# A change to a kernel

A Trainium2 kernel in raw Bass. Each change is traced through the code before it is run; then its result is given, and at the end why.

## The inputs

From the reference program:

~~~python
D_MODEL = 1024
BATCH = 1
SEQ = 512
DEPTH = 1
CHUNK = 64
Q_BLOCK = 128
FOX_HEADS = 8
FOX_HEAD_DIM = 64
FOX_WIDTH = FOX_HEADS * FOX_HEAD_DIM
DIFF_HEADS = 4
DIFF_HALF_DIM = 64
DIFF_HEAD_DIM = 2 * DIFF_HALF_DIM
DIFF_WIDTH = DIFF_HEADS * DIFF_HEAD_DIM
MIX_WIDTH = FOX_WIDTH + DIFF_WIDTH
IN_COLS = 3 * FOX_WIDTH + FOX_HEADS + 3 * DIFF_WIDTH
PEER_HEADS = 8
PEER_N_KEYS = 128
PEER_N_EXPERTS = PEER_N_KEYS * PEER_N_KEYS
PEER_HALF_DIM = 128
PEER_QUERY_DIM = 2 * PEER_HALF_DIM
PEER_TOPK = 16
PEER_TOKEN_BLOCK = 128
RMS_EPS = 1e-6
kernel_name = "hybrid_fox_diffattn_peer_block"
_drawn_inputs = setup_inputs
def setup_inputs(seed: int = 0) -> dict:
    key = jax.random.key(seed)
    ks = jax.random.split(key, 17)
    f32 = jnp.float32
    n = lambda k, shape, sc: jax.random.normal(k, shape, f32) * sc
    return {
        "x": n(ks[0], (BATCH, SEQ, D_MODEL), 1.0),
        "norm1_g": 1.0 + n(ks[1], (DEPTH, D_MODEL), 0.02),
        "w_in": n(ks[2], (DEPTH, D_MODEL, IN_COLS), D_MODEL ** -0.5),
        "b_f": 2.5 + n(ks[3], (DEPTH, FOX_HEADS), 0.5),
        "lambda_q1": n(ks[4], (DEPTH, DIFF_HALF_DIM), 0.1),
        "lambda_k1": n(ks[5], (DEPTH, DIFF_HALF_DIM), 0.1),
        "lambda_q2": n(ks[6], (DEPTH, DIFF_HALF_DIM), 0.1),
        "lambda_k2": n(ks[7], (DEPTH, DIFF_HALF_DIM), 0.1),
        "subln_g": 1.0 + n(ks[8], (DEPTH, DIFF_HEAD_DIM), 0.02),
        "w_out": n(ks[9], (DEPTH, MIX_WIDTH, D_MODEL), MIX_WIDTH ** -0.5),
        "norm2_g": 1.0 + n(ks[10], (DEPTH, D_MODEL), 0.02),
        "peer_w_q": n(ks[11], (DEPTH, D_MODEL, PEER_HEADS * PEER_QUERY_DIM), D_MODEL ** -0.5),
        "peer_sub_keys": n(ks[12], (DEPTH, PEER_HEADS, 2, PEER_N_KEYS, PEER_HALF_DIM), PEER_HALF_DIM ** -0.5),
        "peer_u": n(ks[13], (DEPTH, PEER_N_EXPERTS, D_MODEL), D_MODEL ** -0.5),
        "peer_v": n(ks[14], (DEPTH, PEER_N_EXPERTS, D_MODEL), 0.5),
        "final_g": 1.0 + n(ks[15], (D_MODEL,), 0.02),
    }
def setup_inputs(seed=0):
    import zlib
    import numpy as np
    out = dict(_drawn_inputs(seed))
    spreads = {}
    factors = {}
    for name, (base, spread) in spreads.items():
        noise = np.random.default_rng([zlib.crc32(name.encode()), seed]).standard_normal(out[name].shape)
        drawn = base * np.exp(spread * noise) if base else spread * noise
        out[name] = __import__('jax').numpy.asarray(drawn.astype(out[name].dtype))
    for name, factor in factors.items():
        out[name] = (out[name] * factor).astype(out[name].dtype)
    return out
~~~

## The kernel

This version passes the check below. Parts that the changes do not touch are left out, as marked.

~~~python
import math
from contextlib import ExitStack
import concourse.bass as bass
from concourse import mybir
F32 = mybir.dt.float32
I32 = mybir.dt.int32
U32 = mybir.dt.uint32
ALU = mybir.AluOpType
ACT = mybir.ActivationFunctionType
AX = mybir.AxisListType.X
P = 128
HALF_BANK = 256
BANK = 512
EPS = 1e-6
BIG = 1e30
HUGE = 3e38
LAMBDA_INIT = 0.8 - 0.6 * math.exp(-0.3 * 0)
GROUPS = [[0], [1, 2, 3]]
SEQ_TILES = 4
HOST_HEADS = 7
SHARE_ATTEND = [1.5, 2.2, 3.3, 4.4]
SHARE_ROWS = (3.6, 3.6)
SHARE_COLS = (1.0, 2.2)
EARLY_HEADS = 3
TURN_LAG, VALUES_LAG = 3, 4
JOINS = 3
COLS = 4
U_RING = 4
V_RING = 4
W_RING = 2
EARLY_PLACES = 6
EARLY_SLABS = 18
FORE_PLACES = 4
WARM_UPS = 12
S_RING = 6
LATE_HEADS = 4
LATE_EVERY = 5
BEHIND = 2
FOX = 512
def weight_slabs(w_in, w_out, peer_w_q, heads):
    def rows(a):
        return a.reshape(-1, P, a.shape[1]).transpose(1, 0, 2).reshape(P, -1)
    starts = [base + c for base in (0, FOX, 2 * FOX, 3 * FOX + heads, 4 * FOX + heads, 5 * FOX + heads)
              for c in range(0, FOX, HALF_BANK)]
    d = w_out.shape[0]
    return ([rows(w_in[:, c:c + HALF_BANK]) for c in starts]
            + [rows(w_out[r:r + BANK, c:c + BANK]) for r in range(0, d, BANK) for c in range(0, d, BANK)]
            + [rows(peer_w_q[:, c:c + HALF_BANK]) for c in range(0, peer_w_q.shape[1], HALF_BANK)]
            + [rows(w_in[:, 3 * FOX:3 * FOX + heads])])
def build(nc, x, x_cols, gain_cols, first_halves, slabs, f_cols, b_f, lambda_q1, lambda_k1, lambda_q2, lambda_k2, subln_g,
          norm2_g, sub_cols, peer_u, peer_v, peer_uv, final_g, out):
    _, SEQ, D = x.shape
    KC = D // P
    FH = b_f.shape[1]
    HD = lambda_q1.shape[1]
    DH = subln_g.shape[1]
    NDH = D // 2 // DH
    FW = FH * HD
    TILES = SEQ // P
    K1 = P
    PH = sub_cols.shape[1] // (2 * P)
    TOPK = 16
    SLAB = HALF_BANK
    CHUNK = 64
    slopes = [2.0 ** (-8.0 * (i + 1) / NDH) for i in range(NDH)]
    HEADS = TILES * PH
# ... lines 67 to 72 left out
    N_IN, N_OUT = len(in_kinds), (D // BANK) ** 2
    VALUE_SLABS = [s for s in range(len(in_kinds)) if in_kinds[s][0] == "vb"]
    ITEMS = FH + NDH
    MAPS = FH + 2 * NDH
    def maps_of(item):
        return [item] if item < FH else [FH + 2 * (item - FH), FH + 2 * (item - FH) + 1]
    def item_of(m):
        return m if m < FH else FH + (m - FH) // 2
    def items_of(half):
        return range(FH) if half == 0 else range(FH, ITEMS)
    def run_of(g, half):
        return [(t, it) for t in GROUPS[g] for it in items_of(half)]
    def steps_of(g, half):
        return len(run_of(g, half)) + VALUES_LAG
    def at_step(g, half, step):
        run = run_of(g, half)
        return run[step] if 0 <= step < len(run) else None
# ... lines 90 to 94 left out
    map_no = {tm: i for i, tm in enumerate(map_list)}
    def joined_no(t, item):
        return NDH * t + item - FH
    def parts_of(g, s):
        return list(range(len(GROUPS[g]))) if in_rows(g, s) else [0, 1]
    def turned(g, s):
        return len(GROUPS[g]) == 1 and in_kinds[s][0] not in ("va", "vb")
    def in_rows(g, s):
        return in_kinds[s][0] in ("va", "vb") or turned(g, s)
    def projections(g, lo, hi):
        ps = []
        for s in range(lo, hi):
            ps += [("project", g, s, q) for q in parts_of(g, s)]
            if s > 0 and turned(g, s - 1) and s > lo:
                ps += [("turn", g, s - 1)]
        assert not turned(g, hi - 1)
        return ps
# ... lines 112 to 126 left out
    def woven(a, b):
        def placed(ps):
            total, at, out = sum(share(p) for p in ps), 0.0, []
            for p in ps:
                at += share(p)
                out.append((at / total, p))
            return out
        return [p for _, p in sorted(placed(a) + placed(b), key=lambda x: x[0])]
# ... lines 135 to 145 left out
        def over(t, half):
            return len(items_of(half)) * (tiles.index(t) + 1) - 1 + VALUES_LAG
# ... lines 148 to 150 left out
            fox += [("selq", g, t + 1) for t in tiles[:-1] if s == FH * tiles.index(t) + 2]
# ... lines 152 to 189 left out
    GRP = TOPK // COLS
    SLOTS = HOST_HEADS * GRP
    GAPS = 2 * COLS + 1
# ... lines 193 to 195 left out
    AFTER = [[] for _ in range(SLOTS * GAPS)]
# ... lines 197 to 203 left out
    HOSTED_PIECES = BEFORE + [p for ps in AFTER for p in ps]
    g_late = len(GROUPS) - 1
    LATE_PE, LATE_ACT = {}, {}
    for e in range(LATE_HEADS):
        hd = PH - LATE_HEADS + e
        for step, p in ((0, ("query", g_late, 2 * hd)), (2, ("query", g_late, 2 * hd + 1)), (4, ("keys", g_late, hd))):
# ... lines 210 to 212 left out
    ORDER = HOSTED_PIECES + [LATE_PE[k] for k in sorted(LATE_PE)]
    MM = []
# ... lines 215 to 221 left out
        elif kind in ("forget", "lamrow", "query"):
# ... lines 223 to 242 left out
    MM_HOSTED = mm_no[("keys", PH - LATE_HEADS - 1, GROUPS[-1][-1])] + 1
# ... lines 244 to 248 left out
    def mm_done(name):
        return mm_no[name] + 1
    ON_SCALAR = ("factors", "project", "turn", "mixT", "hT", "query", "keys")
    with ExitStack() as ctx:
        def sb(name, shape, dt=F32):
            return ctx.enter_context(nc.sbuf_tensor(name, shape, dt))
        def sem(name):
            return ctx.enter_context(nc.semaphore(name))
# ... lines 257 to 261 left out
        store = sb("store", [P, PH * 2 * K1 + KC * max_n + KC * SEQ])
# ... lines 263 to 266 left out
        qT = store[:, q_at:k_at].rearrange("p (c n) -> p c n", c=KC)
        kv_t = store[:, k_at:k_at + KC * SEQ].rearrange("p (c n) -> p c n", c=KC)
# ... lines 269 to 279 left out
        mix_mem = sb("mix_mem", [P, 2 * D])
# ... lines 281 to 298 left out
        selq = mix_mem[:, D:D + FH * P].rearrange("p (a b n) -> p a b n", a=FH // 2, b=2)
        caug = sb("caug", [P, SEQ])
# ... lines 301 to 330 left out
        picked = sb("picked", [P, 2, TOPK])
        eidx = [sb(f"eidx{i}", [P, TOPK], I32) for i in range(3)]
        gneg = sb("gneg", [P, 1])
        gexp = sb("gexp", [P, 2, TOPK])
        gate_inv = sb("gate_inv", [P, 2])
        fin_inv = sb("fin_inv", [P, 1])
        gsum = sb("gsum", [P, 1])
        hid = sb("hid", [P, 2, TOPK])
        gel = sb("gel", [P, 2, TOPK])
        coef = sb("coef", [P, 2, TOPK])
        slab_mem = [m[:, k * KC * SLAB:(k + 1) * KC * SLAB]
                    for m in (w_ring[:, :, :, :].rearrange("p s c n -> p (s c n)"),
                              v_ring[:, :, :].rearrange("p a b -> p (a b)"),
                              u_ring[:, :, :].rearrange("p a b -> p (a b)")) for k in range(2)]
        assert len(slab_mem) == EARLY_PLACES
        slab_mem += [map_mem[:, k * KC * SLAB:(k + 1) * KC * SLAB] for k in range(2)]
        MAP_SLABS = [EARLY_SLABS + 2, EARLY_SLABS + 3]
        v_flat = v_all[:, :, :].rearrange("p a b -> p (a b)")
        w_flat = w_ring[:, :, :, :].rearrange("p s c n -> p (s c n)")
        ur_flat = u_ring[:, :, :].rearrange("p a b -> p (a b)")
        vr_flat = v_ring[:, :, :].rearrange("p a b -> p (a b)")
        def halves_of(m):
            return [m[:, k * 2 * D:(k + 1) * 2 * D] for k in range(2)]
        row_mem = [m for flat in (v_flat, map_mem) for m in halves_of(flat)]
        row_mem += [store[:, 0:PH * 2 * K1], mix_mem[:, :]]
        FREE_ROWS = len(row_mem)
        row_mem += [m for flat in (ur_flat, vr_flat) for m in halves_of(flat)]
        RING = len(row_mem)
        row_mem += [m for flat in (w_flat, act_mem) for m in halves_of(flat)]
        FULL_RING = len(row_mem)
        FULL_FROM = LATE_EVERY * LATE_HEADS * COLS + FULL_RING
        place_rows, places = {}, []
        for i in range((HEADS - HOST_HEADS) * TOPK):
            if i < FULL_FROM:
                place = i % RING
            elif i < FULL_FROM + FULL_RING - RING:
                place = RING + i - FULL_FROM
            else:
                place = places[i - FULL_RING]
            places.append(place)
            place_rows.setdefault(place, []).append(i)
        def bank(name):
            return ctx.enter_context(nc.psum_tensor(name, [P, BANK], F32))
        acc = [bank("acc0"), bank("acc1")]
        mm = [bank("mm0"), bank("mm1"), acc[0]]
        sc_b = [bank("sc0"), bank("sc1"), acc[1]]
        tr_b = bank("tr")
        o_b = bank("o")
        x_in = [sem(f"x_in{t}") for t in range(TILES)]
        consts_in = sem("consts_in")
        g1_in = sem("g1_in")
        xt_in = sem("xt_in")
# ... lines 383 to 397 left out
        mm_copied = sem("mm_copied")
# ... lines 399 to 404 left out
        selq_ready = sem("selq_ready")
        sc_full, sc_drained = sem("sc_full"), sem("sc_drained")
# ... lines 407 to 414 left out
        topk_step = sem("topk_step")
# ... lines 416 to 434 left out
        def bank_of(n):
            return (mm if n < MM_HOSTED else mm[0:2] + [sc_b[0]])[n % len(mm)]
        def emptied(name):
            scalar = name[0] in ON_SCALAR
            count = sum((u[0] in ON_SCALAR) == scalar for u in MM[:mm_no[name] + 1])
            return (mm_copied if scalar else mm_drained), count
        FORE_SLABS = slab_order.index((1, N_IN // 2 - 1)) + 1
# ... lines 442 to 449 left out
        def slab_place(n):
            earlier = [m for m in range(n) if slab_places[m] == slab_places[n]]
            return slab_places[n], earlier[-1] if earlier else -1
        def slab_count(n):
            return 1 + (slab_count(slab_place(n)[1]) if slab_place(n)[1] >= 0 else 0)
        def slab_view(n, sl):
            w = slab_mem[slab_place(n)[0]]
            if N_IN <= sl < N_IN + N_OUT:
                return w.rearrange("p (c n) -> p c n", n=BANK)
            return w.rearrange("p (c n) -> p c n", c=KC)
        HOSTED = HOST_HEADS * TOPK
        def row_place(n, c):
            i = TOPK * n + c - HOSTED
            return places[i], place_rows[places[i]].index(i) + 1
        def u_row(n, c):
            return row_mem[row_place(n, c)[0]][:, 0:D]
        def v_row(n, c):
            return row_mem[row_place(n, c)[0]][:, D:2 * D]
        def by_row(n, c):
            return GRP * n + GRP - 2 + c - (GRP - 2) * COLS + 1
        def group_at(k):
            return k // GRP, k // GRP % 2, k % GRP * COLS
        def pieces_in(n, grp, gap):
            return AFTER[(n * GRP + grp) * GAPS + gap]
        TK = 22
        TK_IDX = 21
        PARTS = 9
        UNITS = (TOPK << 8, 1 << 8)
        assert UNITS[1] >= K1
        FIN = 3
        assert PARTS == GAPS
        block = ctx.enter_context(nc.Block())
        @block.sync
        def _(sp):
            sp.dma_start(gain_c[:, :], gain_cols).then_inc(g1_in, 16)
            sp.dma_start(xs[:, :], x_cols[0]).then_inc(xt_in, 16)
            def load_slab(n):
                g, sl = slab_order[n]
                place, before = slab_place(n)
                if before >= 0:
                    sp.wait_ge(mm_full, slab_last_use[slab_order[before]] + 1)
                elif n in MAP_SLABS:
                    sp.wait_ge(pv_done, ITEMS)
                sp.dma_start(slab_mem[place], slabs[sl]).then_inc(slab_in[place], 16)
            mid = KC * SLAB // 2
            sp.dma_start(slab_mem[0][:, 0:mid], first_halves[0]).then_inc(first_slab, 16)
            sp.dma_start(slab_mem[0][:, mid:2 * mid], first_halves[1]).then_inc(slab_in[0], 16)
            load_slab(1)
            sp.dma_start(h[:, 0, :], x[0, 0:P, :]).then_inc(x_in[0], 16)
            for n in range(2, EARLY_PLACES - 1):
                load_slab(n)
# ... lines 501 to 532 left out
        def _(pool):
# ... lines 534 to 536 left out
            for side, unit in enumerate(UNITS):
                nc.gpsimd.iota(place_tags[:, side, :].bitcast(I32), pattern=[[unit, TOPK]], base=0, channel_multiplier=0).then_inc(pool_const, 1)
                nc.gpsimd.memset(place_bits[:, side, :].bitcast(I32), (TOPK - 1) * unit).then_inc(pool_const, 1)
            pool.wait_ge(pool_const, 7)
            nc.gpsimd.affine_select(out=ident[:, :], in_=ident[:, :], compare_op=ALU.not_equal, fill=1.0,
                                    base=0, pattern=[[-1, P]], channel_multiplier=1).then_inc(pool_const, 1)
            nc.gpsimd.affine_select(out=causal[:, SEQ - P:SEQ], in_=causal[:, SEQ - P:SEQ], compare_op=ALU.is_ge, fill=-BIG,
                                    base=0, pattern=[[-1, P]], channel_multiplier=1).then_inc(pool_const, 1)
            def gather_u(n, c):
                if n or c >= U_RING:
                    pool.wait_ge(dot_done, TOPK * n + c + 1 - U_RING)
                nc.gpsimd.indirect_dma_start(
                    out=u_ring[:, c % U_RING, :], out_offset=None, in_=peer_u[0],
                    in_offset=bass.IndirectOffsetOnAxis(ap=eidx[n % 3][:, c:c + 1], axis=0)).then_inc(u_in[c % U_RING], 16)
            def gather_v(n, c):
                if n or c >= V_RING:
                    pool.wait_ge(added, TOPK * n + c + 1 - V_RING)
                nc.gpsimd.indirect_dma_start(
                    out=v_ring[:, c % V_RING, :], out_offset=None, in_=peer_v[0],
                    in_offset=bass.IndirectOffsetOnAxis(ap=eidx[n % 3][:, c:c + 1], axis=0)).then_inc(v_in[c % V_RING], 16)
            def gather_row(n, c):
                place, lap = row_place(n, c)
                if lap > 1:
                    pool.wait_ge(v_used, place_rows[place][lap - 2] + 1)
                elif place == 0:
                    pool.wait_ge(pv_done, len(item_list))
                elif place == FREE_ROWS - 1:
                    pool.wait_ge(mm_full, mm_done(("mixT", TILES - 1, 1)))
                elif place == FREE_ROWS:
                    pool.wait_ge(dot_done, HOSTED)
                elif place == FREE_ROWS + 2:
                    pool.wait_ge(added, HOSTED)
                elif place == RING:
                    pool.wait_ge(mm_full, len(MM))
                nc.gpsimd.indirect_dma_start(
                    out=row_mem[place], out_offset=None, in_=peer_uv,
                    in_offset=bass.IndirectOffsetOnAxis(ap=eidx[n % 3][:, c:c + 1], axis=0)).then_inc(row_in[place], 16)
            def numbers_of(n):
                pool.wait_ge(topk_step, TK * n + TK_IDX)
            numbers_of(0)
            for c in range(COLS):
                if c == 2:
                    pool.wait_ge(mm_full, mm_done(("query", 0, 2)))
                gather_u(0, c)
            for n in range(HOST_HEADS):
                for c in range(TOPK):
                    ahead = TOPK * n + c + COLS
                    if ahead < HOSTED:
                        if ahead % TOPK == 0:
                            numbers_of(n + 1)
                        gather_u(ahead // TOPK, ahead % TOPK)
                    elif ahead - HOSTED < FREE_ROWS:
                        if ahead == HOSTED:
                            numbers_of(HOST_HEADS)
                        gather_row(HOST_HEADS, ahead - HOSTED)
                    if TOPK * n + c >= (BEHIND - 1) * COLS:
                        gather_v(*divmod(TOPK * n + c - (BEHIND - 1) * COLS, TOPK))
# ... lines 594 to 603 left out
        def _(pe):
            def mm_bank(name):
                n = mm_no[name]
                if n >= len(mm):
                    pe.wait_ge(*emptied(MM[n - len(mm)]))
                return bank_of(n)
            def transposes(name, src):
                b = mm_bank(name)
                for j in range(4):
                    last = nc.tensor.transpose(b[:, j * P:(j + 1) * P], src(j), ident[:, :])
                last.then_inc(mm_full, 1)
            def slab(g, sl):
                n = slab_order.index((g, sl))
                pe.wait_ge(slab_in[slab_place(n)[0]], 16 * slab_count(n))
                return slab_view(n, sl)
            def rows_out(name, j, w):
                bk = mm_bank(name)
                for c in range(KC):
                    if name[1:3] == (0, 0) and c % 4 == 0:
                        pe.wait_ge(xt_ready, c // 4 + 1)
                        if c:
                            pe.wait_ge(slab_in[0], 16)
                        else:
                            pe.wait_ge(first_slab, 16)
                    last = nc.tensor.matmul(bk[:, 0:SLAB], (qT if name[0] == "query" else actT)[:, c, j * P:(j + 1) * P], w[:, c, :],
                                            start=(c == 0), stop=(c == KC - 1))
                last.then_inc(mm_full, 1)
            def cols_out(name, n, w, q):
                bk = mm_bank(name)
                for c in range(KC):
                    last = nc.tensor.matmul(bk[:, 0:n], w[:, c, q * P:(q + 1) * P], actT[:, c, 0:n],
                                            start=(c == 0), stop=(c == KC - 1))
                last.then_inc(mm_full, 1)
            def first_query():
                w = slab(0, N_IN + N_OUT)
                bks = [mm_bank(("query", 0, c2)) for c2 in range(2)]
                for hf in range(2):
                    pe.wait_ge(*emptied(("hT", 0, hf)))
                    for c2 in range(2):
                        for c in range(4 * hf, 4 * hf + 4):
                            last = nc.tensor.matmul(bks[c2][:, 0:P], w[:, c, c2 * P:(c2 + 1) * P], qT[:, c, 0:P],
                                                    start=(c == 0), stop=(c == KC - 1))
                        if hf:
                            last.then_inc(mm_full, 1)
            def turn(name, at):
                bk = mm_bank(name)
                for q in range(2):
                    last = nc.tensor.transpose(bk[:, q * P:(q + 1) * P], staged[:, at, q * P:(q + 1) * P], ident[:, :])
                last.then_inc(mm_full, 1)
            def piece(kind, *p):
# ... lines 654 to 666 left out
                elif kind == "forget":
# ... lines 668 to 670 left out
                    if p[0] == 0:
# ... lines 672 to 674 left out
                        pe.wait_ge(*emptied(("forget", 0)))
                        nc.tensor.transpose(mm_bank(("fturn", 0))[0:FH, 0:P], f_rows[:, :], ident[:, :]).then_inc(mm_full, 1)
                        return
                    for c in range(KC):
                        last = nc.tensor.matmul(bk[0:FH, 0:n], wf[:, c, :], actT[:, c, 0:n], start=(c == 0), stop=(c == KC - 1))
                    last.then_inc(mm_full, 1)
                elif kind == "lamrow":
                    pe.wait_ge(dve_const, 1)
                    nc.tensor.matmul(mm_bank(("lamrow",))[:, 0:1], ones_row[:, :], lam_s[0:1, 4:5],
                                     start=True, stop=True).then_inc(mm_full, 1)
                elif kind == "attend":
                    attend(*p)
# ... lines 687 to 703 left out
                elif kind == "hT":
                    for hf in range(2):
                        pe.wait_ge(*emptied(("outproj", p[0], N_OUT - 2 + hf, p[1])))
                        transposes(("hT", p[1], hf), lambda j: h[:, p[1], (4 * hf + j) * P:(4 * hf + j + 1) * P])
                        if p[0] == 0 and hf == 0:
                            pe.wait_ge(factors_ready, later)
                            nc.tensor.matmul(mm_bank(("factors",))[:, 0:later * P], ones_block, factor_diag,
                                             start=True, stop=True).then_inc(mm_full, 1)
                elif kind == "query":
                    g, c2 = p
# ... lines 714 to 727 left out
                    if (g, hd) != (0, 0):
                        pe.wait_ge(*emptied(("query", g, 2 * hd + 1)))
                    pe.wait_ge(subk_in, 16)
                    for j, t in enumerate(GROUPS[g]):
                        bk = mm_bank(("keys", hd, t))
                        for sd in range(2):
                            if (g, hd) == (0, 0):
                                pe.wait_ge(*emptied(("query", 0, sd)))
                            c2 = 2 * hd + sd
                            last = nc.tensor.matmul(bk[:, sd * K1:(sd + 1) * K1], qyT[:, c2 % 3, j * P:(j + 1) * P], subkT[:, c2, :],
                                                    start=True, stop=True)
                        last.then_inc(mm_full, 1)
            def attend(g, half, step):
                if step == 0 and (g, half) == (0, 1):
                    pe.wait_ge(*emptied(("turn", 0, VALUE_SLABS[0] - 1)))
                elif step == 0:
                    pe.wait_ge(*emptied(("project", g, N_IN // 2 * (half + 1) - 1, len(GROUPS[g]) - 1)))
                if half == 0:
                    scores(g, half, step)
                    turned_map(g, half, step)
                else:
                    turned_map(g, half, step)
                    scores(g, half, step)
                values(g, half, step)
            def scores(g, half, step):
                if at_step(g, half, step):
                    t, it = at_step(g, half, step)
                    nk, j = P * (t + 1), GROUPS[g].index(t)
                    if it == 0:
                        pe.wait_ge(selq_ready, 2 * (t + 1))
                    for m in maps_of(it):
                        k = map_no[(t, m)]
                        if k >= len(sc_b):
                            pe.wait_ge(sc_drained, k + 1 - len(sc_b))
                        bk = sc_b[k % len(sc_b)]
                        if m < FH:
                            lo, ch = HD * (m % 2), m // 2
                        else:
                            lo, ch = HD * ((m - FH) % 2), KC // 2 + (m - FH) // 2
                        mo = nc.tensor.matmul(bk[:, 0:nk], qT[lo:lo + HD, ch, j * P:(j + 1) * P], kv_t[lo:lo + HD, ch, 0:nk],
                                              start=True, stop=(m >= FH))
                        if m < FH:
                            mo = nc.tensor.matmul(bk[:, 0:nk], selq[lo:lo + 40, m // 2, t % 2, :], caug[lo:lo + 40, 0:nk], start=False, stop=True)
                        mo.then_inc(sc_full, 1)
            def turned_map(g, half, step):
                if at_step(g, half, step - TURN_LAG):
                    t, it = at_step(g, half, step - TURN_LAG)
                    k = item_no[(t, it)]
                    if it < FH:
                        pe.wait_ge(exp_done, map_no[(t, it)] + 1)
                    else:
                        pe.wait_ge(comb_done, 2 * (NDH * t + it - FH + 1))
                    if k >= 1:
                        pe.wait_ge(tr_drained, k)
                    slot = map_no[(t, maps_of(it)[0])] % S_RING
                    for q in range(t + 1):
                        cols = slice(q * P, (q + 1) * P)
                        if it < FH:
                            last = nc.tensor.transpose(tr_b[:, cols], s_maps[:, slot, cols], ident[:, :])
                        else:
                            second = map_no[(t, maps_of(it)[1])] % S_RING
                            nc.tensor.matmul(tr_b[:, cols], s_maps[:, slot, cols], first_diag[:, joined_no(t, it) % JOINS, :],
                                             start=True, stop=False)
                            last = nc.tensor.matmul(tr_b[:, cols], s_maps[:, second, cols], diag[:, joined_no(t, it) % JOINS, :],
                                                    start=False, stop=True)
                    last.then_inc(tr_full, 1)
            def values(g, half, step):
                if at_step(g, half, step - VALUES_LAG):
                    t, it = at_step(g, half, step - VALUES_LAG)
                    k = item_no[(t, it)]
                    pe.wait_ge(tr_drained, k + 1)
                    if it == items_of(half)[0] and half_no[(t, half)] > 0:
                        pe.wait_ge(o_drained, half_no[(t, half)])
                    if g == 0 and it >= FH:
                        pe.wait_ge(*emptied(("project", 0, VALUE_SLABS[(it - FH) * DH // SLAB], 0)))
                    w = HD if it < FH else DH
                    col = HD * it if it < FH else DH * (it - FH)
                    vcol = col if it < FH else FW + col
                    for q in range(t + 1):
                        last = nc.tensor.matmul(o_b[:, col:col + w], pT[:, k % 2, q * P:(q + 1) * P], v_all[:, q, vcol:vcol + w],
                                                start=(q == 0), stop=(q == t))
                    last.then_inc(pv_done, 1)
            def peer_group(n, g0):
                for c in range(g0, g0 + COLS):
                    first = (n == HOST_HEADS or n % PH == 0) and c == 0
                    if first and n == HOST_HEADS:
                        pe.wait_ge(*emptied(MM[MM_HOSTED - 1]))
                        pe.wait_ge(*emptied(next(u for u in reversed(MM) if u[0] not in ON_SCALAR)))
                        pe.wait_ge(sc_drained, len(map_list))
                    elif first:
                        pe.wait_ge(acc_drained, 2 * (n // PH))
                    if first and n // PH == TILES - 1:
                        first = False
# ... lines 821 to 823 left out
                    place, lap = row_place(n, c)
                    pe.wait_ge(row_in[place], 16 * lap)
                    pe.wait_ge(diag_done, TOPK * n + c + 1 - HOSTED)
                    for half in range(2):
# ... lines 828 to 848 left out
        def _(act):
            asked = [0]
            given = [0]
            def mm_wait(name):
                act.wait_ge(mm_full, mm_done(name))
                return bank_of(mm_no[name])
            def four(b):
                return b[:, :].rearrange("p (c n) -> p c n", c=4)
            def root(dst, src, scale, count=None):
                asked[0] += 1
                given[0] += 1
                act.wait_ge(norm_ask, asked[0])
                nc.scalar.activation(dst, src, ACT.Sqrt, scale=scale, bias=eps[:, 0:1]).then_inc(act_norm, 1)
            def norm_rows(kind, t, st):
                nc.scalar.activation(xs[:, :] if t else hn[:, :], h[:, t, :], ACT.Square,
                                     accum_out=stat[:, st:st + 1]).then_inc(squared, 1)
                act.wait_ge(squared, squares[(kind, t)])
                nc.scalar.activation(stat[:, st + 1:st + 2], stat[:, st:st + 1], ACT.Sqrt, scale=1.0 / D,
                                     bias=eps[:, 0:1]).then_inc(act_norm, 1)
                given[0] += 1
            def query_scale(knd, ch):
                return HD ** -0.5 if knd == "qa" else -(HD ** -0.5) / slopes[ch - KC // 2]
            def piece(kind, *p):
# ... lines 872 to 891 left out
                elif kind == "project":
# ... lines 893 to 904 left out
                    else:
                        ch = col // P + q + (KC // 2 if knd in ("qb", "kb") else 0)
                        if knd in ("ka", "kb"):
                            t0 = GROUPS[g][0] * P
                            nc.scalar.activation(kv_t[:, ch, t0:t0 + n], bk[:, 0:n], ACT.Copy).then_inc(mm_copied, 1)
                        else:
                            nc.scalar.activation(qT[:, ch, 0:n], bk[:, 0:n], ACT.Copy, scale=query_scale(knd, ch)).then_inc(mm_copied, 1)
                elif kind == "turn":
                    g, sl = p
# ... lines 914 to 922 left out
                elif kind == "mixT":
# ... lines 924 to 926 left out
                    if hf == 0:
                        nc.scalar.activation(qT[:, 0:4, j * P:(j + 1) * P], four(bk), ACT.Copy).then_inc(mm_copied, 1)
                    else:
                        act.wait_ge(dve_const, 1)
                        nc.scalar.activation(qT[:, 4:8, j * P:(j + 1) * P], four(bk), ACT.Copy, scale=sub_c[:, 0:1]).then_inc(mm_copied, 1)
                elif kind == "hT":
                    g, t = p
# ... lines 934 to 989 left out
                elif kind == "selq" and p[0]:
                    g, t = p
                    act.wait_ge(c_ready, 2 * (g + 1))
                    if t > 1:
                        act.wait_ge(sc_full, map_no[(t - 2, FH - 1)] + 1)
                    for odd in range(2):
                        own = HD * odd + 32
                        for a in range(FH // 2):
                            last = nc.scalar.activation(selq[own:own + FH, a, t % 2, :], c_all[:, t * P:(t + 1) * P], ACT.Copy,
                                                        scale=ident[0:FH, 2 * a + odd:2 * a + odd + 1])
                        last.then_inc(selq_ready, 1)
                elif kind == "attend":
                    g, half, step = p
                    if at_step(g, half, step - TURN_LAG):
# ... lines 1004 to 1006 left out
                        if k >= 2:
                            act.wait_ge(pv_done, k - 1)
                        nc.scalar.activation(pT[:, k % 2, 0:nk], tr_b[:, 0:nk], ACT.Copy).then_inc(tr_drained, 1)
                    if at_step(g, half, step):
                        t, it = at_step(g, half, step)
                        for m in maps_of(it):
                            k = map_no[(t, m)]
                            act.wait_ge(sc_drained, k + 1)
                            s = s_maps[:, k % S_RING, 0:P * (t + 1)]
                            nc.scalar.activation(s, s, ACT.Exp, scale=-1.0, bias=negmax[t % 2][:, m:m + 1],
                                                 accum_out=rowsum[t % 2][:, m:m + 1]).then_inc(exp_done, 1)
                        if half == 1:
                            m1, m2 = maps_of(it)
                            k, sums = joined_no(t, it), rowsum[t % 2]
                            if k == 0:
                                act.wait_ge(lam_ready, 1)
                            act.wait_ge(exp_done, map_no[(t, m2)] + 1)
                            if k >= JOINS:
                                act.wait_ge(tr_full, item_no[((k - JOINS) // NDH, FH + (k - JOINS) % NDH)] + 1)
# ... lines 1026 to 1029 left out
            def gate_exp(n):
                act.wait_ge(topk_step, TK * n + TK_IDX)
                nc.scalar.activation(gneg[:, :], top_v[:, 0:1], ACT.Copy, scale=-1.0).then_inc(gneg_done, 1)
                if n > 1:
                    act.wait_ge(coef_done, GRP * (n - 1))
                act.wait_ge(gneg_done, n + 1)
                nc.scalar.activation(gexp[:, n % 2, :], top_v[:, :], ACT.Exp, bias=gneg[:, 0:1], accum_out=gsum[:, 0:1]).then_inc(gexp_done, 1)
            def gelu(n, par, g0):
                act.wait_ge(dot_done, TOPK * n + g0 + COLS)
                nc.scalar.activation(gel[:, par, g0:g0 + COLS], hid[:, par, g0:g0 + COLS], ACT.Gelu).then_inc(gelu_done, 1)
            def peer_group(n, par, g0):
                gelu(n, par, g0)
                act.wait_ge(coef_done, GRP * n + g0 // COLS + 1)
                for c in range(COLS):
                    if TOPK * n + g0 + c >= HOSTED + COLS:
                        act.wait_ge(v_used, TOPK * n + g0 + c + 1 - COLS - HOSTED)
                    nc.scalar.activation(diag[:, c, :], ident[:, :], ACT.Copy,
                                         scale=coef[:, par, g0 + c:g0 + c + 1]).then_inc(diag_done, 1)
            def peer_last(n, par, g0):
                for c in range(g0, g0 + COLS):
                    act.wait_ge(dot_done, TOPK * n + c + 1)
                    nc.scalar.activation(gel[:, par, c:c + 1], hid[:, par, c:c + 1], ACT.Gelu).then_inc(gelu_done, 1)
                    act.wait_ge(coef_done, by_row(n, c))
                    act.wait_ge(v_used, TOPK * n + c + 1 - COLS - HOSTED)
                    nc.scalar.activation(diag[:, c - g0, :], ident[:, :], ACT.Copy,
                                         scale=coef[:, par, c:c + 1]).then_inc(diag_done, 1)
            def fin_last(t):
                nc.scalar.activation(stat[:, 7:8], eps[:, :], ACT.Sqrt)
                act.wait_ge(v_used, PH * TOPK * TILES - HOSTED)
                for half in range(2):
                    if half:
                        act.wait_ge(last_made, 1)
                    nc.scalar.activation(xs[:, half * BANK:(half + 1) * BANK], acc[half][:, :], ACT.Square,
                                         accum_out=stat[:, 8 + half:9 + half]).then_inc(last_squared, 1)
                act.wait_ge(fin_step, FIN * t + 1)
                nc.scalar.activation(stat[:, 7:8], stat[:, 10:11], ACT.Sqrt, scale=1.0 / D, bias=eps[:, 0:1]).then_inc(fin_root, 1)
                act.wait_ge(fin_step, FIN * t + 2)
                nc.scalar.activation(fin[:, 0:BANK], fin[:, 0:BANK], ACT.Copy, scale=fin_inv[:, 0:1]).then_inc(last_scaled, 1)
            def fin_rt(t):
                act.wait_ge(fin_step, FIN * t + 1)
                nc.scalar.activation(stat[:, 7:8], stat[:, 6:7], ACT.Sqrt, scale=1.0 / D, bias=eps[:, 0:1]).then_inc(fin_root, 1)
# ... lines 1071 to 1102 left out
        def _(dve):
# ... lines 1104 to 1106 left out
            def link(ins):
                chain[0] += 1
                ins.then_inc(dve_chain, 1)
                dve.wait_ge(dve_chain, chain[0])
            def from_act(ins, steps=1):
                ins.then_inc(norm_ask, 1)
                rooted[0] += steps
                dve.wait_ge(act_norm, rooted[0])
            def mm_wait(name):
                dve.wait_ge(mm_full, mm_done(name))
                return bank_of(mm_no[name])
            def four(b):
                return b[:, :].rearrange("p (c n) -> p c n", c=4)
            def half_of(odd):
                return ident[0:FH, 0:FH].rearrange("p (a b) -> p a b", b=2)[:, :, odd]
            def norm_root():
                rooted[0] += 1
                dve.wait_ge(act_norm, rooted[0])
            def piece(kind, *p):
# ... lines 1126 to 1144 left out
                elif kind == "forget":
# ... lines 1146 to 1162 left out
                    for lo in (0, HD):
                        nc.vector.tensor_scalar(caug[lo:lo + FH, t0:t0 + n], c_all[:, t0:t0 + n], -1.0, None, ALU.mult).then_inc(c_ready, 1)
                    dve.wait_ge(c_ready, 2 * (g + 1))
                elif kind == "selq" and p[0] == 0:
                    g, t = p
                    if t > 1:
                        dve.wait_ge(sc_full, map_no[(t - 2, FH - 1)] + 1)
                    for odd in range(2):
                        own = HD * odd + 32
                        nc.vector.tensor_tensor(out=selq[own:own + FH, :, t % 2, :],
                                                in0=c_all[:, t * P:(t + 1) * P].unsqueeze(1).broadcast_to([FH, FH // 2, P]),
                                                in1=half_of(odd).unsqueeze(2).broadcast_to([FH, FH // 2, P]),
                                                op=ALU.mult).then_inc(selq_ready, 1)
                elif kind == "lambda":
                    link(nc.vector.tensor_tensor(out=lam_in[:, 0:2, :], in0=lam_in[:, 0:2, :], in1=lam_in[:, 2:4, :], op=ALU.mult))
# ... lines 1178 to 1188 left out
                elif kind == "mix":
                    g, t = p
                    dve.wait_ge(exp_done, map_no[(t, MAPS - 1)] + 1)
                    sums = rowsum[t % 2][:, FH:MAPS].rearrange("p (a b) -> p a b", b=2)
                    both, own = rinv[t % 2][:, FH:FH + NDH], rinv[t % 2][:, 0:NDH]
# ... lines 1194 to 1219 left out
                elif kind == "query" and p == (1, 1):
                    norm_root()
                    first, end = GROUPS[1][0], GROUPS[1][-1] + 1
                    nc.vector.reciprocal(rstd2[:, first:end], stat2[:, TILES + first:TILES + end]).then_inc(rstd2_ready, 1)
                    dve.wait_ge(rstd2_ready, 2)
            def attend(g, half, step):
                if at_step(g, half, step):
                    t, it = at_step(g, half, step)
                    nk = P * (t + 1)
                    for m in maps_of(it):
                        k = map_no[(t, m)]
                        dve.wait_ge(sc_full, k + 1)
                        if k >= S_RING:
                            t0, m0 = map_list[k - S_RING]
                            dve.wait_ge(tr_full, item_no[(t0, item_of(m0))] + 1)
                        strip, scale = (causal, -1.0) if m < FH else (dist, slopes[(m - FH) // 2])
                        nc.vector.tensor_tensor_reduce(out=s_maps[:, k % S_RING, 0:nk], in0=sc_b[k % len(sc_b)][:, 0:nk],
                                                       in1=strip[:, SEQ - nk:SEQ], scale=scale, scalar=HUGE,
                                                       op0=ALU.add, op1=ALU.min, accum_out=negmax[t % 2][:, m:m + 1]).then_inc(sc_drained, 1)
                if half == 0 and at_step(g, half, step - VALUES_LAG):
                    t, it = at_step(g, half, step - VALUES_LAG)
# ... lines 1241 to 1249 left out
            def after_topk(n, k):
                dve.wait_ge(topk_step, TK * n + k)
            def topk_first(n, par):
                dve.wait_ge(*emptied(("keys", n % PH, n // PH)))
                def after(k):
                    after_topk(n, k)
                s1 = [key_sc[:, n, 0:K1], key_sc[:, n, K1:2 * K1]]
                for q in range(2):
                    nc.vector.max(tk_v[:, q, 0:8], s1[q]).then_inc(topk_step, 1)
                for q in range(2):
                    after(q + 1)
                    nc.vector.match_replace(tk_w[:, q, :], tk_v[:, q, 0:8], s1[q], -HUGE).then_inc(topk_step, 1)
                for q in range(2):
                    nc.vector.max_index(tk_i[:, q, 0:8], tk_v[:, q, 0:8], s1[q]).then_inc(topk_step, 1)
                for q in range(2):
                    after(q + 3)
                    nc.vector.max(tk_v[:, q, 8:16], tk_w[:, q, :]).then_inc(topk_step, 1)
                for q in range(2):
                    after(q + 7)
                    nc.vector.max_index(tk_i[:, q, 8:16], tk_v[:, q, 8:16], tk_w[:, q, :]).then_inc(topk_step, 1)
                nc.vector.tensor_tensor(out=cand[:, :, :], in0=tk_v[:, 0, :].unsqueeze(2).broadcast_to([P, TOPK, TOPK]),
                                        in1=tk_v[:, 1, :].unsqueeze(1).broadcast_to([P, TOPK, TOPK]),
                                        op=ALU.add).then_inc(topk_step, 1)
            def topk_second(n, par, part):
                def after(k):
                    after_topk(n, k)
                cf = cand[:, :, :].rearrange("p a b -> p (a b)")
                wf_ = cand_w[:, :, :].rearrange("p a b -> p (a b)")
                if part == 0:
                    after(11)
                    nc.vector.max(top_v[:, 0:8], cf).then_inc(topk_step, 1)
                elif part == 1:
                    after(12)
# ... lines 1283 to 1313 left out
            def topk_gates(n, par):
                dve.wait_ge(gexp_done, n + 1)
                nc.vector.reciprocal(gate_inv[:, par:par + 1], gsum[:, :]).then_inc(topk_step, 1)
                after_topk(n, 22)
            def dot(n, par, c):
                dve.wait_ge(u_in[c % U_RING], 16 * (TOPK // U_RING) * n + 16 * (c // U_RING + 1))
                nc.vector.tensor_tensor_reduce(out=u_ring[:, c % U_RING, :], in0=u_ring[:, c % U_RING, :], in1=hn[:, :],
                                               scale=1.0, scalar=0.0, op0=ALU.mult, op1=ALU.add,
                                               accum_out=hid[:, par, c:c + 1]).then_inc(dot_done, 1)
            def row_dot(n, par, c):
                place, lap = row_place(n, c)
                dve.wait_ge(row_in[place], 16 * lap)
                nc.vector.tensor_tensor_reduce(out=u_row(n, c), in0=u_row(n, c), in1=hn[:, :],
                                               scale=1.0, scalar=0.0, op0=ALU.mult, op1=ALU.add,
                                               accum_out=hid[:, par, c:c + 1]).then_inc(dot_done, 1)
            def last_rows(n, par, g0):
                for c in range(g0, g0 + COLS):
                    place, lap = row_place(n, c)
                    dve.wait_ge(row_in[place], 16 * lap)
                    nc.vector.tensor_tensor_reduce(out=u_row(n, c), in0=u_row(n, c), in1=hn[:, :],
                                                   scale=1.0, scalar=0.0, op0=ALU.mult, op1=ALU.add,
                                                   accum_out=hid[:, par, c:c + 1]).then_inc(dot_done, 1)
                    dve.wait_ge(gelu_done, by_row(n, c))
                    nc.vector.scalar_tensor_tensor(out=coef[:, par, c:c + 1], in0=gel[:, par, c:c + 1], scalar=gate_inv[:, par:par + 1],
                                                   in1=gexp[:, par, c:c + 1], op0=ALU.mult, op1=ALU.mult).then_inc(coef_done, 1)
            def coefs(n, par, g0):
                dve.wait_ge(gelu_done, GRP * n + g0 // COLS + 1)
                nc.vector.scalar_tensor_tensor(out=coef[:, par, g0:g0 + COLS], in0=gel[:, par, g0:g0 + COLS], scalar=gate_inv[:, par:par + 1],
                                               in1=gexp[:, par, g0:g0 + COLS], op0=ALU.mult, op1=ALU.mult).then_inc(coef_done, 1)
            def add_row(n, par, c):
                dve.wait_ge(v_in[c % V_RING], 16 * (TOPK // V_RING) * n + 16 * (c // V_RING + 1))
                dve.wait_ge(coef_done, GRP * n + c // COLS + 1)
                if n or c:
                    dve.wait_ge(added, TOPK * n + c)
                ht = h[:, n // PH, :]
                nc.vector.scalar_tensor_tensor(out=ht, in0=v_ring[:, c % V_RING, :], scalar=coef[:, par, c:c + 1], in1=ht,
                                               op0=ALU.mult, op1=ALU.add).then_inc(added, 1)
            def hn_tile(t):
                ht = h[:, t, :] if isinstance(t, int) else h[:, bass.ds(t, 1), :].rearrange("p a n -> p (a n)")
                rt = rstd2[:, t:t + 1] if isinstance(t, int) else rstd2[:, bass.ds(t, 1)]
                nc.vector.scalar_tensor_tensor(out=hn[:, :], in0=ht, scalar=rt, in1=g2b[:, :], op0=ALU.mult, op1=ALU.mult).then_inc(hn_ready, 1)
                dve.wait_ge(hn_ready, t + 1)
# ... lines 1356 to 1414 left out
            def topk_all(n, par):
                topk_first(n, par)
                for part in range(PARTS):
                    topk_second(n, par, part)
            def next_head(n, par, grp):
                if grp == 0:
                    if n == 0:
                        topk_gates(n, par)
                    topk_first(n + 1, 1 - par)
                elif grp == 1:
                    for part in range(PARTS):
                        topk_second(n + 1, 1 - par, part)
                elif grp == 3:
                    topk_gates(n + 1, 1 - par)
            def later_cols():
                dve.wait_ge(cols_in, 16 * later)
                dve.wait_ge(*emptied(("factors",)))
                rows = factor_rows.rearrange("p (t n) -> p t n", t=later)
                for c in range(KC):
                    nc.vector.scalar_tensor_tensor(out=actT[:, c, :].rearrange("p (t n) -> p t n", t=later),
                                                   in0=v_all[:, 1:TILES, c * P:(c + 1) * P], scalar=g1c[:, c:c + 1], in1=rows,
                                                   op0=ALU.mult, op1=ALU.mult).then_inc(cols_ready, 1)
# ... lines 1437 to 1497 left out
_TABLES = ('peer_u', 'peer_v')
_INS = ['x', 'x_cols', 'gain_cols', 'first_halves', 'slabs', 'f_cols', 'b_f', 'lambda_q1', 'lambda_k1', 'lambda_q2', 'lambda_k2', 'subln_g',
        'norm2_g', 'sub_cols', 'peer_u', 'peer_v', 'peer_uv', 'final_g']
def kernel(**inputs):
# ... lines 1502 to 1516 left out
    for name in _INS:
        a = _np.ascontiguousarray(given[name])
        arrays[f"in_{name}_dram"] = a
        args.append(nc.dram_tensor(f"in_{name}_dram", a.shape, _mybir.dt.from_np(a.dtype), kind="ExternalInput").ap())
    shape = inputs['x'].shape
    args.append(nc.dram_tensor("out_0_dram", shape, _mybir.dt.from_np(_np.dtype('float32')), kind="ExternalOutput").ap())
# ... lines 1523 to 1526 left out
~~~

## The check

Each version is built for the chip and then run in the instruction-level simulator with its race detector on. The run must end, and the outputs must be finite and agree with the reference within bounds. A version can fail by a data race, a semaphore race, a deadlock, NaN or inf, wrong values, a read of memory that it has not written, or a refusal by the build. The simulator fills memory that was never written with NaN and refuses most reads of bytes that still belong to an earlier tile.

## Change 1, to the kernel above

~~~diff
--- before.py
+++ after.py
@@ -17,7 +17,7 @@
 LAMBDA_INIT = 0.8 - 0.6 * math.exp(-0.3 * 0)
 GROUPS = [[0], [1, 2, 3]]
 SEQ_TILES = 4
-HOST_HEADS = 7
+HOST_HEADS = 6
 SHARE_ATTEND = [1.5, 2.2, 3.3, 4.4]
 SHARE_ROWS = (3.6, 3.6)
 SHARE_COLS = (1.0, 2.2)
@@ -33,7 +33,7 @@
 FORE_PLACES = 4
 WARM_UPS = 12
 S_RING = 6
-LATE_HEADS = 4
+LATE_HEADS = 5
 LATE_EVERY = 5
 BEHIND = 2
 FOX = 512
@@ -749,26 +749,34 @@
                     turned_map(g, half, step)
                     scores(g, half, step)
                 values(g, half, step)
+            def pair_scores(g, step):
+                t, first = at_step(g, 0, step)
+                nk, j = P * (t + 1), GROUPS[g].index(t)
+                if first == 0:
+                    pe.wait_ge(selq_ready, 2 * (t + 1))
+                both = [(HD * (m % 2), m // 2, map_no[(t, m)]) for m in (first, first + 1)]
+                for lo, ch, k in both:
+                    if k >= len(sc_b):
+                        pe.wait_ge(sc_drained, k + 1 - len(sc_b))
+                    nc.tensor.matmul(sc_b[k % len(sc_b)][:, 0:nk], qT[lo:lo + HD, ch, j * P:(j + 1) * P], kv_t[lo:lo + HD, ch, 0:nk],
+                                     start=True, stop=False)
+                for lo, ch, k in both:
+                    nc.tensor.matmul(sc_b[k % len(sc_b)][:, 0:nk], selq[lo:lo + 40, ch, t % 2, :], caug[lo:lo + 40, 0:nk],
+                                     start=False, stop=True).then_inc(sc_full, 1)
             def scores(g, half, step):
-                if at_step(g, half, step):
+                if half == 0:
+                    if step % 2 == 0 and at_step(g, half, step):
+                        pair_scores(g, step)
+                elif at_step(g, half, step):
                     t, it = at_step(g, half, step)
                     nk, j = P * (t + 1), GROUPS[g].index(t)
-                    if it == 0:
-                        pe.wait_ge(selq_ready, 2 * (t + 1))
                     for m in maps_of(it):
                         k = map_no[(t, m)]
                         if k >= len(sc_b):
                             pe.wait_ge(sc_drained, k + 1 - len(sc_b))
-                        bk = sc_b[k % len(sc_b)]
-                        if m < FH:
-                            lo, ch = HD * (m % 2), m // 2
-                        else:
-                            lo, ch = HD * ((m - FH) % 2), KC // 2 + (m - FH) // 2
-                        mo = nc.tensor.matmul(bk[:, 0:nk], qT[lo:lo + HD, ch, j * P:(j + 1) * P], kv_t[lo:lo + HD, ch, 0:nk],
-                                              start=True, stop=(m >= FH))
-                        if m < FH:
-                            mo = nc.tensor.matmul(bk[:, 0:nk], selq[lo:lo + 40, m // 2, t % 2, :], caug[lo:lo + 40, 0:nk], start=False, stop=True)
-                        mo.then_inc(sc_full, 1)
+                        lo, ch = HD * ((m - FH) % 2), KC // 2 + (m - FH) // 2
+                        nc.tensor.matmul(sc_b[k % len(sc_b)][:, 0:nk], qT[lo:lo + HD, ch, j * P:(j + 1) * P], kv_t[lo:lo + HD, ch, 0:nk],
+                                         start=True, stop=True).then_inc(sc_full, 1)
             def turned_map(g, half, step):
                 if at_step(g, half, step - TURN_LAG):
                     t, it = at_step(g, half, step - TURN_LAG)
~~~

### Trace

1. The hunks in order.
   - `HOST_HEADS` 7→6: `SLOTS`, `HOSTED`, `AFTER`, `places`, and the Pool, PE, ACT and DVE counts offset by `HOSTED`.
   - `LATE_HEADS` 4→5: `LATE_PE`, `MM_HOSTED`, `FULL_FROM`.
   - New `pair_scores`: for half 0, both heads of a pair at an even step. It touches `sc_b`, `qT`, `kv_t`, `selq`, `caug`, `sc_full`, and waits on `sc_drained` and `selq_ready`.
   - `scores`: half 0 goes to `pair_scores`. Half 1 keeps one closed matmul per map, and the `it == 0` wait leaves it.

2. Is every fox map issued exactly once? `run_of(0, 0)` has 8 items and `run_of(1, 0)` has 24. Even steps 0, 2, 4, 6 give `first` = 0, 2, 4, 6 for tile 0. In group 1, step 8 gives t=2, first=0, and step 22 gives t=3, first=6, so no pair straddles a tile. Steps 8 to 11 of group 0 get None from `at_step`. Each map makes one increment of `sc_full`, on its closing matmul, in map order, so DVE's `sc_full >= k+1` means what it meant.

3. Are the pair's operands the former ones? For m=5, `lo`=64 and `ch`=2. The old code had `lo = HD * (m % 2)`, `ch = m // 2` and `selq[..., m // 2, ...]`, which are the same slices. The K=40 operands start at partition 0 or 64, as before. Shapes are [64,128] by [64,nk] with nk up to 512, one fp32 bank.

4. Do the two open accumulation groups disturb each other? Maps k and k+1 use banks k%3 and (k+1)%3, always distinct. The Trainium skill's PSUM page confines a first matmul's clearing of written-bits to its own bank and quadrants. The order is A-start, B-start, A-add, B-add. A's add finds A's bits still set, since B's start clears another bank. Row tiles 0 and 64 may overlap in time, but the different-row-tile collision needs a shared bank. The two matmuls of one map keep the same row start. The sums stay intact.

5. Is a bank overwritten before its drain? Each start matmul follows its own wait. At step 2, k=2 has none and k=3 waits for 1, which is map 0 drained from bank 0. At step 6, k=6 waits for 4 and k=7 for 5 (map 4, bank 1). With group 1 starting at k=16, step 10 gives k=26 and 27, waiting for 24 and 25. Each wait names the previous occupant's drain. The three-bank ring holds.

6. Can the earlier issue deadlock? At step s the second score needs the map of step s-2 drained. DVE drains that after `tr_full` for the map six earlier, the item of step s-8. PE turned that item at step s-5, before reaching s. Concretely, group 1 step 10 needs step 8's map, whose slot needs step 2's item, turned at PE step 5. ACT's turn copy and exponential for those items are also earlier. For step 0 of group 1, the needed maps belong to group 0 half 1, whose lag steps have run. `map_list` is left out, but its order is implied by the ring indexing. No cycle appears.

7. Does the pair read anything produced only between steps s and s+1? The `qT` and `kv_t` fox chunks are covered at step 0 by `emptied(("project", g, N_IN // 2 * (half + 1) - 1, ...))`. `selq` has two increments per tile, and `selq_ready >= 2 * (t + 1)` precedes both heads. `caug` is ordered through the `c_ready` wait ahead of `selq`. Dropping the wait from half 1 loses nothing, because `it == 0` never occurs there.

8. Is `selq` rewritten under a reader? Tile 3's piece sits at step 10 and waits for `sc_full` of (1, 7) plus one. That map's `selq` matmul is issued at step 6 now and carries the increment. The even head's last read, m=6, is issued before it, and matmuls complete in order. The wait still covers both.

9. Row places. `RING`=10, `FULL_RING`=14 and `FULL_FROM`=5·5·4+14=114. Rows 0 to 113 take i%10, rows 114 to 117 take places 10 to 13, and row 118 takes `places[104]`=4. At 118, places 0 to 3 were last used at 110 to 113 and place 4 at 104, so the rotation by 14 is consistent. The total is 26·16=416 rows. `row_in` and `v_used` both use these tables.

10. Does Pool's `mm_full >= len(MM)` at place 10 block PE's own late work? The late key for e=4 has base 20 plus 4, if the partly left out key expression follows `LATE_EVERY`. That is group 24, rows 96 to 99. Rows up to 113 are gathered before row 114 blocks, so PE can get there.

11. Are late keys in time for top-k? Head 7 of tile 1 is n=15, with its `topk_first` in n=13 group 3, which is group (13-6)·4+3=31 after hosting; its keys come at about 24. Head 3 (n=11) is needed at group 15 and done at about 4. Heads 4, 5 and 6 are needed at 19, 23 and 27 and done at about 9, 14 and 19. The slack is ample. `qyT[c2 % 3]` still sees query, query, keys per head.

12. Counts with `HOSTED`=96. `gather_u` stops at 95, and `gather_row(6, 0..3)` runs in the last hosted laps after `numbers_of(6)`. PE waits `diag_done >= 16n+c+1-96`, starting at 1 for n=6. ACT's `v_used` guard starts at row 100 with value 1. `first` holds at n=6, and n=7 continues in `acc`. `u_in` counts use n alone, while parity uses n%2. These agree.

13. Place 4 is `store[:, 0:PH * 2 * K1]`, with no first-lap wait. Could it still hold live data, now that head 7's top-k follows the first row gathers? Were it the scores of tile 0, `numbers_of(6)` would not cover head 7, whose `topk_first` runs in n=6. The definitions of `key_sc` and `subkT` are left out. A linear `key_sc` of 8192 columns from column 0 would lie over `qT`, so that guess is not supported. The printed lines do not settle this place.

14. `mm_bank` around the new `MM_HOSTED`. Hosted n%3==2 uses `acc[0]` and later ones use `sc_b[0]`. `peer_group` at n=6 waits for `emptied(MM[MM_HOSTED - 1])`, the last DVE unit and all `sc_drained` before accumulating. The boundary moves with `LATE_HEADS`. The hosted distribution over 216 gaps (lines 193–203), `pieces_of` and the late helpers are left out.

15. Weighing. The paired scores close on bank distinctness and per-map waits. The head counts are consistent where printed. The riskiest new access is the odd head's start matmul into its bank, closed by `pe.wait_ge(sc_drained, k + 1 - len(sc_b))`. What remains is the unseen life of place 4, which would show as a data race. The forecast is a pass, with that reservation.

Verdict before the run: it passes the check (chance of passing: 62 in 100).

### Result

The version failed with a data race.

~~~text
RaceCondition: Single-core race (core 0)
READ(store) without proper synchronization with prior op WRITE(store) that updates row_in4 to 16, but this READ only waited on row_in4 >= 0. The prior op is SDMA packets on SWDGE queue 0 (qPoolDynamic) engines 0,1,2,3,4,5,6,7,8,9,10,11,12,13,14,15 (#192 on engine 0).
Prior Instruction I-956 :  PL DMACopy out=[dt.float32@store_set:[[9216, 128], [1, 2048]]] in=[dt.float32@in_peer_uv_dram_set:[[2048, 16384], [1, 2048]], dt.int32@eidx0_set+4:[[16, 128], [1, 1]], R[Pool_last_index_954]] queue=qPoolDynamic mode=Copy oob_is_err=True cce_op=AluOpType.bypass single_packet=False ant_dge_precooked=False  update:S[row_in4]+=16
Current Instruction I-9482 : DVE Max wait:S[mm_copied]>=49 out=[dt.float32@tk_v_set:[[32, 128], [1, 8]]] in=[dt.float32@store_set+1792:[[9216, 128], [1, 128]]]  update:S[topk_step]++1
~~~

## Trying a fix

Step 13 names it: the read at `store_set+1792` is head 7's `key_sc`; I-956 fills place 4 with row (6, 4), and `numbers_of(6)` stops a head short. `HOST_HEADS = 6` set it off. Place 4 must wait for `topk_first(7)`, hoisted so Pool's wait cannot withhold remaining hosted v rows.

~~~diff
--- before.py
+++ after.py
@@ -561,4 +561,6 @@
                 elif place == 0:
                     pool.wait_ge(pv_done, len(item_list))
+                elif place == FREE_ROWS - 2:
+                    pool.wait_ge(topk_step, TK * (PH - 1) + 11)
                 elif place == FREE_ROWS - 1:
                     pool.wait_ge(mm_full, mm_done(("mixT", TILES - 1, 1)))
@@ -1429,5 +1431,6 @@
                     if n == 0:
                         topk_gates(n, par)
-                    topk_first(n + 1, 1 - par)
+                    if n + 1 != PH - 1:
+                        topk_first(n + 1, 1 - par)
                 elif grp == 1:
                     for part in range(PARTS):
@@ -1435,4 +1438,6 @@
                 elif grp == 3:
                     topk_gates(n + 1, 1 - par)
+                    if n + 2 == PH - 1:
+                        topk_first(n + 2, par)
             def later_cols():
                 dve.wait_ge(cols_in, 16 * later)
~~~

`topk_first` makes 11 increments, so the wait for `TK * (PH - 1) + 11` follows every read of head 7's scores. The hoisted call follows `topk_gates(6)` in head 5's last group, so the count of `topk_step` keeps its order, and it needs no row from place 4. The left-out Pool and DVE tails could still order work unexpectedly, and later uses of the moved late heads were hidden by this stop. A pass is likelier than not. Chance of passing: 76 in 100.

The patched version failed with a data race.

~~~text
RaceCondition: Single-core race (core 0)
READ(store) without proper synchronization with prior op WRITE(store) that updates row_in4 to 16, but this READ only waited on row_in4 >= 0. The prior op is SDMA packets on SWDGE queue 0 (qPoolDynamic) engines 0,1,2,3,4,5,6,7,8,9,10,11,12,13,14,15 (#192 on engine 0).
Prior Instruction I-957 :  PL DMACopy out=[dt.float32@store_set:[[9216, 128], [1, 2048]]] in=[dt.float32@in_peer_uv_dram_set:[[2048, 16384], [1, 2048]], dt.int32@eidx0_set+4:[[16, 128], [1, 1]], R[Pool_last_index_955]] queue=qPoolDynamic mode=Copy oob_is_err=True cce_op=AluOpType.bypass single_packet=False ant_dge_precooked=False  update:S[row_in4]+=16
Current Instruction I-9501 : DVE Max wait:S[mm_copied]>=49 out=[dt.float32@tk_v_set:[[32, 128], [1, 8]]] in=[dt.float32@store_set+1792:[[9216, 128], [1, 128]]]  update:S[topk_step]++1
~~~

### A second try, on top of the first

The first try found the right writer and reader, but its patch fell short. Its wait and its extra call are present, yet the same race shows. The DVE number rises from I-9482 to I-9501. One is the new Pool wait, seen as I-956 becoming I-957. The other 18 match one `topk_first`: 11 instructions and 7 waits. So the call added to `next_head` ran, and the `Max` in the message is a second `topk_first(7)`, likely made by the left-out DVE loop after the hosted heads, not by group 0 of `next_head`. The early call raises `topk_step` to 165 and frees Pool, while the later one reads `store_set+1792` under place 4. Head 7 must be scanned once, early, and the later call must add nothing. A guard inside `topk_first` reaches every caller.

~~~diff
--- before.py
+++ after.py
@@ -1261,4 +1261,6 @@
                 dve.wait_ge(topk_step, TK * n + k)
             def topk_first(n, par):
+                if n == PH - 1 and par is not None:
+                    return
                 dve.wait_ge(*emptied(("keys", n % PH, n // PH)))
                 def after(k):
@@ -1431,6 +1433,5 @@
                     if n == 0:
                         topk_gates(n, par)
-                    if n + 1 != PH - 1:
-                        topk_first(n + 1, 1 - par)
+                    topk_first(n + 1, 1 - par)
                 elif grp == 1:
                     for part in range(PARTS):
@@ -1439,5 +1440,5 @@
                     topk_gates(n + 1, 1 - par)
                     if n + 2 == PH - 1:
-                        topk_first(n + 2, par)
+                        topk_first(n + 2, None)
             def later_cols():
                 dve.wait_ge(cols_in, 16 * later)
~~~

Only the call with `None` now scans head 7, after the gates of head 6. It leaves `tk_i` and `cand` for the later `topk_second(7)`, and every head again makes 22 increments. Pool's wait for 165 then covers the last read of that store region. Head 5's last group needs nothing from place 4, so a deadlock looks unlikely. Unseen uses of the moved row places or of the five late heads remain the risk. Chance of passing: 76 in 100.

The patched version passed the check.

The run confirms the cure: Pool waits for 165, and the score reads end at 160. The wait alone, without the hoist, was never run, and neither was a chip. The hoist rests on guesses at left-out Pool and DVE loops. Given up is overlap: Pool's later gathers queue behind that wait, five steps longer than needed. The hoist relies on `next_head` running for head 5, so another `HOST_HEADS` needs it rechecked.

## Why change 1 failed

A reused buffer must wait for its last reader. The rule comes from message and code: place 4 has no first-lap wait, so only waits that Pool passed earlier, such as `numbers_of(HOST_HEADS)`, protected it. With 7 that meant 22·7+21 = 175, past head 7's score reads at 160; with 6 it is 153. The Trainium skill's architecture page says engines synchronize only through semaphores, so a chip could choose experts from gathered row data (not run).

The trace in hindsight. Step 13 went wrong. It found the place with "no first-lap wait" and saw that "`numbers_of(6)` would not cover head 7". It then called the guess "not supported" because "A linear `key_sc` of 8192 columns from column 0 would lie over `qT`". That argued from an assumed layout for all 32 heads, while only tile 0's eight mattered.

The printed code pointed the other way. `store` is sized with a first term `PH * 2 * K1`, the place is exactly that slice, and `topk_first` reads 2·K1 columns per head: eight heads, one tile. Step 15 kept place 4 as a reservation that "would show as a data race", but still ranked the odd head's start matmul as the riskiest new access and forecast a pass.

Step 12 checked that `gather_row(6, 0..3)` follows `numbers_of(6)`, but did not carry the count on to row (6, 4).

The first try then took `next_head` for the caller of `topk_first(7)`. Its run showed a call that its edit had not removed, likely in a left-out loop; the patched version guards `topk_first` itself, whoever calls it. With both calls head 7 would make 33 increments of `topk_step`, not 22, so that try's claim that the count keeps its order did not hold.

To carry over. When a change moves the head at which buffers begin to be reused, list each reused place that has no wait of its own. For each, compare the count that implicitly protected it with the step of the last reader, in numbers before and after the change.
